# A change to a kernel

A Trainium2 kernel in raw Bass. Each change is traced through the code before it is run; then its result is given, and at the end why.

## The inputs

From the reference program:

~~~python
D_MODEL = 1024
BATCH = 1
SEQ = 256
DEPTH = 4
DEC_BATCH = 8
DEC_SEQ = 8
PAST_LEN = 2048
PAGE_SIZE = 128
N_MIXERS = 3
LAYER_MIXER = tuple(i % N_MIXERS for i in range(DEPTH))
N_RWKV = LAYER_MIXER.count(0)
N_MLA = LAYER_MIXER.count(1)
N_GDN = LAYER_MIXER.count(2)
N_VRES = max(N_RWKV - 1, 0)
NORM_EPS = 1e-6
RW_N = 64
RW_H = D_MODEL // RW_N
RW_DECAY_LORA = 64
RW_A_LORA = 64
RW_V_LORA = 32
RW_G_LORA = 160
RW_LNX_EPS = 64e-5
MLA_H = 16
MLA_NOPE = 64
MLA_ROPE = 32
MLA_V = 64
MLA_Q_LORA = 512
MLA_KV_LORA = 256
MLA_SCALE = (MLA_NOPE + MLA_ROPE) ** -0.5
ROPE_THETA = 10000.0
Q_BLOCK = 128
GDN_QK_H = 8
GDN_V_H = 16
GDN_DK = 128
GDN_DV = 128
GDN_QK_DIM = GDN_QK_H * GDN_DK
GDN_V_DIM = GDN_V_H * GDN_DV
GDN_CONV_DIM = 2 * GDN_QK_DIM + GDN_V_DIM
GDN_IN = GDN_CONV_DIM + GDN_V_DIM + 2 * GDN_V_H
GDN_CONV = 4
GDN_CHUNK = 64
D_FF = 2816
FFN_CONV = 3
kernel_name = 'hybrid_rwkv7_mla_gdn_convffn_step'
~~~

The reference program's inputs, by name, type and shape:

~~~text
x_prompt: float32 [1, 256, 1024]
x_sample: float32 [8, 8, 1024]
state_rwkv_wkv: float32 [2, 8, 16, 64, 64]
state_rwkv_shift: float32 [2, 8, 1024]
cache_mla_latent: float32 [1, 160, 128, 256]
cache_mla_krope: float32 [1, 160, 128, 32]
state_gdn_S: float32 [1, 8, 16, 128, 128]
state_gdn_conv: float32 [1, 8, 3, 4096]
state_ffn_conv: float32 [4, 8, 2, 5632]
page_table: int32 [8, 16]
norm_w: float32 [4, 4, 1024]
rw_mu: float32 [2, 6, 1024]
rw_wrkv: float32 [2, 3, 1024, 1024]
rw_w0: float32 [2, 1024]
rw_w1: float32 [2, 1024, 64]
rw_w2: float32 [2, 64, 1024]
rw_a0: float32 [2, 1024]
rw_a1: float32 [2, 1024, 64]
rw_a2: float32 [2, 64, 1024]
rw_v0: float32 [1, 1024]
rw_v1: float32 [1, 1024, 32]
rw_v2: float32 [1, 32, 1024]
rw_g1: float32 [2, 1024, 160]
rw_g2: float32 [2, 160, 1024]
rw_kk: float32 [2, 1024]
rw_ka: float32 [2, 1024]
rw_rk: float32 [2, 16, 64]
rw_lnx_w: float32 [2, 1024]
rw_lnx_b: float32 [2, 1024]
rw_wo: float32 [2, 1024, 1024]
mla_w_in: float32 [1, 1024, 800]
mla_q_norm: float32 [1, 512]
mla_kv_norm: float32 [1, 256]
mla_w_qb: float32 [1, 512, 1536]
mla_w_uk: float32 [1, 256, 16, 64]
mla_w_uv: float32 [1, 256, 16, 64]
mla_wo: float32 [1, 1024, 1024]
gdn_w_in: float32 [1, 1024, 6176]
gdn_conv_w: float32 [1, 4, 4096]
gdn_a_log: float32 [1, 16]
gdn_dt_bias: float32 [1, 16]
gdn_norm_w: float32 [1, 128]
gdn_wo: float32 [1, 2048, 1024]
ffn_w_up: float32 [4, 1024, 5632]
ffn_conv_w: float32 [4, 3, 5632]
ffn_conv_b: float32 [4, 5632]
ffn_w_down: float32 [4, 2816, 1024]
~~~

## The kernel

This version passes the check below. Parts that the changes do not touch are left out, as marked.

~~~python
from contextlib import ExitStack
import numpy as np
import concourse.bass as bass
from concourse import mybir
F32 = mybir.dt.float32
I32 = mybir.dt.int32
ALU = mybir.AluOpType
ACT = mybir.ActivationFunctionType
AX = mybir.AxisListType
P = 128
D, SEQ, DEC, STEPS = 1024, 256, 8, 8
DEPTH, DFF = 4, 2816
# ... lines 13 to 22 left out
PAGE, PAGES, LAT, ROPE = 128, 16, 256, 32
POOL = 160
MH, NOPE = 16, 64
# ... lines 26 to 28 left out
def constants():
    i = np.arange(P)
    cols = {}
    cols["ident"] = np.eye(P)
# ... lines 33 to 41 left out
    cols["group4"] = (i[:, None] // 32) == np.arange(4)[None, :]
# ... lines 43 to 62 left out
    pos = np.concatenate([np.arange(SEQ), np.tile(PAGE * PAGES + np.arange(8), 8)]).astype(np.float32)
# ... lines 64 to 72 left out
    for mla in (False, True):
        at, out, off = {}, [], 0
        for k, v in cols.items():
            if (k in ("swap", "spread", "group4", "causal", "causal8", "cos", "sin")) == mla:
# ... lines 77 to 92 left out
SHARED = {
# ... lines 94 to 105 left out
    "sample_attention_products": "turn_done score_done sp_done s_values ol_done",
# ... lines 107 to 120 left out
    "prompt_attention_copies": "p_exp pt po",
    "sample_attention_copies": "c_turned_a s_exp sp_turned ol_turned",
# ... lines 123 to 151 left out
    "sample_softmax": "c_turned s_gmax s_masked s_maxr s_max sp_turned_d s_sum s_rec s_out",
# ... lines 153 to 162 left out
    def to(self, name, step, n=1):
        sem = SEMAPHORE_OF.get(name, name)
        self.count[sem] = self.count.get(sem, 0) + n
        self.found[name, step] = self.count[sem]
        return self.sem(sem), n
    def at(self, name, step):
        return self.sem(SEMAPHORE_OF.get(name, name)), (self.values[name, step] if self.values else 1)
def build(nc, io, values, layers=DEPTH):
    ctx = ExitStack()
    with ctx:
        sig = Signals(nc, ctx, values)
        to, at = sig.to, sig.at
        def sb(name, shape, dt=F32):
            return ctx.enter_context(nc.sbuf_tensor(name, shape, dt))
        psum = [ctx.enter_context(nc.psum_tensor(f"bank{b}", [P, 512], F32)) for b in range(8)]
# ... lines 178 to 191 left out
        SMALL = sb("small", [P, 1936])
        PG = sb("pages", [1, DEC * PAGES], I32)
# ... lines 194 to 215 left out
        ident, ones, onesB = const("ident"), const("ones"), const("onesB")
# ... lines 217 to 221 left out
        def add_weight(key, w, k, n0, n1, k0=0):
# ... lines 223 to 225 left out
        def add_rows(key, parts, p0=0):
# ... lines 227 to 288 left out
        def bank(pe, key, *read_by, which=None):
            b = banks["ring"][banks["n"] % len(banks["ring"])] if which is None else which
            banks["n"] += which is None
            for step in banks["free"][b]:
                pe.wait_ge(*at(*step))
            banks["free"][b] = read_by
            banks["of"][key] = b
            return psum[b][:, :]
        def of(key):
            return psum[banks["of"][key]][:, :]
        def mm(pe, out, lhsT, rhs, first, last):
            return pe.matmul(out, lhsT, rhs, start=first, stop=last, skip_group_check=True)
        def turn_half(pe, out, ap, hs):
            return mm(pe, out, ap, ident[hs, hs], True, True)
# ... lines 303 to 458 left out
        def sums_before(key):
            if key[0] == "gwo":
                i = 2 * key[1] + key[2]
                return ("g_gated", (1, (2, 4, 7)[i])) if i < 3 else weight_used[("gwo",) + divmod(i - 3, 2)]
# ... lines 463 to 596 left out
        def tap_bank(l, n):
            return psum[taps["banks", l][n % 2]][:, 0:336]
# ... lines 599 to 621 left out
        def pe_ffn(pe, l):
# ... lines 623 to 633 left out
            for n, (c, half, j, m) in enumerate(order):
                if n < 4:
                    continue
                if n // 2 in FASTS:
                    if j == 0:
                        pe_fast_up(pe, l, c, half)
                    continue
# ... lines 641 to 657 left out
        def pe_tails(pe, l):
            for g, (first, n) in enumerate([(0, 4), (4, 3)]):
                ps = bank(pe, ("tail", l, g), ("tail_rows", (l, g)))
                for i in range(first, first + n):
# ... lines 662 to 664 left out
                    ins = pe.transpose(ps[0:b - a, (i - first) * P:(i - first + 1) * P], TAIL[:, a:b], ident)
# ... lines 666 to 905 left out
        def pe_prologue(pe):
            pe.wait_ge(*at("const_in", 0))
            for g in range(6):
                half, t = divmod(g, 3)
# ... lines 910 to 912 left out
                for i in range(4):
                    c = (4 * half + i) * P
                    ins = pe.transpose(ps[:, i * P:i * P + n], stage_x[0:n, t, c:c + P], ident[0:n, 0:n])
# ... lines 916 to 918 left out
            for i in range(EARLY):
                pe.transpose(ps[:, i * P:i * P + P], stage_par[:, i, :], ident)
            pe.transpose(ps[:, EARLY * P:EARLY * P + P], stage_shift, ident).then_inc(*to("pro_turned", 6))
        def dve_prologue(dve):
            dve.memset(EB[:, 0:1], EPS)
            dve.memset(EB[:, 1:2], LNX_EPS).then_inc(*to("eps", 0))
            for g in range(6):
                half, t = divmod(g, 3)
# ... lines 927 to 947 left out
        def pe_late_states(pe):
            pe.wait_ge(*at("late_in", 0))
            for g, (what, tiles) in enumerate(late):
                ps = bank(pe, ("late", g), ("late_copied", g))
                for n, tile in enumerate(tiles):
                    src, r = late_tile(*tile)
                    ins = pe.transpose(ps[:, n * P:n * P + r], src, ident[0:r, 0:r])
# ... lines 955 to 972 left out
        def pe_final(pe):
            q = 4 * layers - 1
            for g in range(6):
                t, half = divmod(g, 2)
                n = P if t < 2 else 64
                ps = bank(pe, ("y", g), ("y_rows", g))
                for i in range(4):
# ... lines 980 to 982 left out
                    ins = pe.transpose(ps[0:n, i * P:(i + 1) * P], X[:, m, t * P:t * P + n], ident)
                ins.then_inc(*to("y_turned", g))
        def act_final(act):
            for g in range(6):
                t, half = divmod(g, 2)
# ... lines 988 to 1024 left out
        def pe_rwkv(pe, l):
# ... lines 1026 to 1031 left out
            pe.transpose(ps[0:72, 0:P], SHO, ident).then_inc(*to("shift_turned", l))
# ... lines 1033 to 1238 left out
        def dve_rwkv(dve, l):
# ... lines 1240 to 1303 left out
            for b in (B7, BR):
                part = block(b)[:, :, SEQ:NT].rearrange("p m (b s) -> p m b s", b=DEC)
                ins = dve.tensor_tensor(part, part, GE[:, :, 4:12].unsqueeze(3).broadcast_to([P, MT, DEC, 8]), ALU.subtract)
# ... lines 1307 to 1393 left out
        def chunk_part(k):
            return divmod(k, 3)
# ... lines 1396 to 1406 left out
        def pe_pair_in(pe, l, j):
            pe.wait_ge(*at(f"sin{j}", (l, j)))
            ps = bank(pe, ("sin", l, j), ("m0", (l, j)))
            for g in range(4):
                ins = pe.transpose(ps[:, g * P:(g + 1) * P], SIN[j][:, g, :], ident)
# ... lines 1412 to 1420 left out
        def pe_pair_out(pe, l, j):
            ps = bank(pe, ("sout", l, j), ("sout", (l, j)))
            pe.wait_ge(*at("m_new", (l, j)))
            for g in range(4):
                ins = pe.transpose(ps[:, g * P:(g + 1) * P], M0[j % 4][:, g * P:(g + 1) * P], ident)
# ... lines 1426 to 1429 left out
        def dve_pair_in(dve, l, j):
            dve.wait_ge(*at("sin_turned", (l, j)))
            dve.tensor_tensor(by_batch(M0[j % 4]), by_batch(of(("sin", l, j))),
                              GE[:, j, 4:12].unsqueeze(2).broadcast_to([P, DEC, 64]), ALU.mult).then_inc(*to("m0", (l, j)))
        def dve_pair_read(dve, l, j):
            dve.wait_ge(*at("z_done", (l, j)))
            dve.tensor_tensor(ZB[j % 2].rearrange("p u (a c) -> p (u a) c", c=16),
                              of(("z", l, j))[:, 0:256].rearrange("p (a c) -> p a c", c=16),
                              const("zmask").unsqueeze(1).broadcast_to([P, 16, 16]), ALU.mult).then_inc(*to("z", (l, j)))
# ... lines 1439 to 1455 left out
        def pool_first_level(pool, l, n):
            un = unit_of(n, l)
            pool.wait_ge(*at("am", (l, n, 3)))
            pool.tensor_tensor(un["off"], un["am"][:, :, 0:64], const("hlev0").unsqueeze(1).broadcast_to([P, 4, 64]),
                               ALU.mult).then_inc(*to("off", (l, n, 0)))
        def pool_rwkv_chunks(pool, l):
            pool.wait_ge(*at("prepared", (l, 7)))
            half = const("half")
            def by_half(dst, src):
                return pool.tensor_tensor(dst.rearrange("p c (h t) -> p c h t", h=2),
                                          src.unsqueeze(2).broadcast_to([P, src.shape[1], 2, 64]),
                                          half.unsqueeze(1).unsqueeze(3).broadcast_to([P, src.shape[1], 2, 64]), ALU.mult)
# ... lines 1468 to 1470 left out
            def values(j):
# ... lines 1472 to 1474 left out
                pool.tensor_tensor(VM[j % 2], unit_of(8 + j // 4)["tv"][:, j % 4, 0:64].unsqueeze(1).broadcast_to([P, DEC, 64]),
                                   const("batch8").unsqueeze(2).broadcast_to([P, DEC, 64]), ALU.mult).then_inc(*to("vm", (l, j)))
# ... lines 1477 to 1632 left out
        def pe_rwkv_samples(pe, l):
            i2 = const("i2")
            def updates(j):
                s, el = divmod(j, 4)
# ... lines 1637 to 1644 left out
            for j in range(8):
                s, el = divmod(j, 4)
# ... lines 1647 to 1752 left out
        def dve_chunk_in(dve, l, n, el):
# ... lines 1754 to 1757 left out
            dve.tensor_tensor(unit_of(n)["am"][:, el, :].rearrange("p (x n) -> p x n", x=2),
                              of(("am", l, n, el))[:, 0:256].rearrange("p (x n) -> p x n", x=2),
                              const("amask_" + batch(n)[0]).unsqueeze(1).broadcast_to([P, 2, P]), ALU.mult)\
               .then_inc(*to("am", (l, n, el)))
        def dve_level(dve, l, n, lev):
            idb = const("i2").unsqueeze(1).broadcast_to([P, 4, 64])
# ... lines 1764 to 1777 left out
        def dve_level_product(dve, l, n, lev):
            un = unit_of(n, l)
            dve.wait_ge(*at("pmm", (l, n, lev)))
            dve.tensor_tensor(un["p"], of(("p", l, n, lev))[:, 0:256].rearrange("p (a b) -> p a b", a=4),
                              const(f"low{lev}").unsqueeze(1).broadcast_to([P, 4, 64]), ALU.mult).then_inc(*to("p", (l, n, lev)))
# ... lines 1783 to 1826 left out
        def dve_rwkv_samples(dve, l):
# ... lines 1828 to 1835 left out
            for j in range(8):
# ... lines 1837 to 1843 left out
                dve.tensor_tensor(SAM[j % 2], of(("sa", l, "s", j))[:, 0:64].unsqueeze(1).broadcast_to([P, DEC, 64]),
                                  const("batch8").unsqueeze(2).broadcast_to([P, DEC, 64]), ALU.mult).then_inc(*to("sam", (l, j)))
# ... lines 1846 to 1937 left out
        def pe_gdn(pe, l):
# ... lines 1939 to 1950 left out
            def turn_rows():
                for g, (first, n) in enumerate([(0, 4), (4, 3)]):
                    ps = bank(pe, ("gtail", g), ("gtail_rows", g))
                    for i in range(first, first + n):
# ... lines 1955 to 1957 left out
                        ins = pe.transpose(ps[0:b - a, (i - first) * P:(i - first + 1) * P], TAILG[:, a:b], ident)
# ... lines 1959 to 1961 left out
                for k, row in enumerate((0, 3, 4)):
                    for c in range(5):
                        for x, hs in enumerate(sides):
                            o = (5 * k + c) * 8
                            mm(pe, ps[hs, o:o + 8], MID[:, row, c * 64:c * 64 + 64], ident[:, x:16:2], True, True)\
# ... lines 1967 to 2024 left out
        def pe_gdn_in(pe, l, n):
# ... lines 2026 to 2036 left out
            if n < 8:
                ps = bank(pe, ("eg", n), ("g_eg", n))
                for x in range(2):
                    h = 2 * n + x
                    ins = mm(pe, ps[:, x * SEQ:x * SEQ + SEQ], ident[:, h:h + 1].broadcast_to([P, P]), MID[:, 3, 0:SEQ], True, True)
                ins.then_inc(*to("eg_done", n))
            for key, src in (("vt", OV), ("kq", None), ("kt", KD)):
                ps = bank(pe, (key, n), (key, n) if src else ("kq_read", n))
                for el in range(4):
                    i, c = g_block(n, el)
                    out = ps[:, el * P:el * P + P]
                    if src:
                        ins = pe.transpose(out, src[i][:, c].rearrange("p x t -> p (x t)"), ident)
# ... lines 2050 to 2089 left out
        def pe_gdn_norm(pe, s, i, which=None):
            ps = bank(pe, ("gn", s, i), ("gn_ln", (s, i)), which=which)
# ... lines 2092 to 2094 left out
        def pe_gdn_decayed(pe, i):
# ... lines 2096 to 2098 left out
            for x in range(2):
                h = 2 * i + x
                ins = mm(pe, ps[:, 0:256].rearrange("p (k x t) -> p k x t", k=2, x=2)[:, :, x, :], ident[:, h:h + 1].broadcast_to([P, P]),
                         MID[:, 2, 0:P].rearrange("p (k t) -> p k t", k=2), True, True)
            ins.then_inc(*to("kqe_done", i))
        def pe_gdn_samples(pe, l):
            def read(i, x):
                h = 2 * i + x
                ps = bank(pe, ("gks", h), ("gs_ot", h), which=h % 4)
# ... lines 2108 to 2112 left out
            turn = {"n": 0}
            def ring(key, *read_by):
                turn["n"] += 1
                return bank(pe, key, *read_by, which=4 + turn["n"] % 4)
            for x in range(2):
                read(0, x)
            for i in range(8):
# ... lines 2120 to 2130 left out
                if i:
                    pe_gdn_norm(pe, 1, i - 1, which=4 + (turn["n"] + 1) % 4)
                    turn["n"] += 1
                if i < 2:
                    pe_gdn_norm(pe, 0, 6 + i, which=4 + (turn["n"] + 1) % 4)
                    turn["n"] += 1
# ... lines 2137 to 2151 left out
                pe.transpose(ps[:, 0:P], OT[i % 2], ident).then_inc(*to("got_done", i))
            pe_gdn_norm(pe, 1, 7, which=4 + (turn["n"] + 1) % 4)
# ... lines 2154 to 2353 left out
        def dve_gdn(dve, l):
# ... lines 2355 to 2418 left out
            dve.tensor_tensor(R(4)[:, 0:SEQ].rearrange("p (c t) -> p c t", c=4),
                              pr[:, :, 63:64].broadcast_to([16, 4, 64]), pr, ALU.subtract)
            sm = sample(R(3)[:, SEQ:NT])
            dve.tensor_tensor(sample(R(4)[:, SEQ:NT]), sm[:, :, 7:8].broadcast_to([16, DEC, 8]), sm, ALU.subtract)\
# ... lines 2423 to 2433 left out
            dve.tensor_copy(GSEL, ident[:, 0:16].unsqueeze(2).broadcast_to([P, GH, 64])).then_inc(*to("g_sel", 0))
# ... lines 2435 to 2468 left out
        def dve_gdn_in(dve, l, members):
# ... lines 2470 to 2478 left out
            for n in members:
# ... lines 2480 to 2491 left out
                dve.tensor_tensor(un["aq"], un["aq"], mask.unsqueeze(1).broadcast_to([P, 4, 64]), ALU.mult).then_inc(*to("g_aq", n))
                if n < 8:
# ... lines 2494 to 2496 left out
                    dve.tensor_tensor(EQ[n % 4][:, :, 64:SEQ], EQ[n % 4][:, :, 64:SEQ],
                                      GQ[:, n, 64:SEQ].unsqueeze(1).broadcast_to([P, 2, 192]), ALU.mult).then_inc(*to("qg", n))
# ... lines 2499 to 2518 left out
        def dve_gdn_decayed(dve, i):
# ... lines 2520 to 2522 left out
            dve.tensor_tensor(GQ[:, i, 0:P].rearrange("p (x t) -> p x t", x=2), ps[:, 0],
                              GQ[:, i, SEQ:NT].unsqueeze(1).broadcast_to([P, 2, 64]), ALU.mult)
# ... lines 2525 to 2532 left out
        def dve_gdn_samples(dve, l):
            def scale_states(i):
                h = 2 * i
                dve.wait_ge(*at("gks_done", h))
                for g in range(2):
                    part = SGS[h % NSTATE][g]
                    dve.tensor_tensor(part, part, GLS[:, h, 4 * g:4 * g + 4].unsqueeze(2).broadcast_to([P, 4, P]), ALU.mult)\
# ... lines 2540 to 2565 left out
        def pool_gdn(pool, l):
# ... lines 2567 to 2580 left out
            def key_query_mask(h):
                i, x = divmod(h, 2)
# ... lines 2583 to 2596 left out
            for i in range(8):
# ... lines 2598 to 2601 left out
                pool.tensor_tensor(KGM[i % 2], GUNIT[n % 4]["kg"][:, el, :].unsqueeze(1).broadcast_to([P, DEC, P]),
                                   const("batch8").unsqueeze(2).broadcast_to([P, DEC, P]), ALU.mult).then_inc(*to("kgm", i))
# ... lines 2604 to 2610 left out
            for i in range(1, 8):
                half_sums(pool, ("gwo",) + divmod(i, 2), POOL_SUM)
# ... lines 2613 to 2618 left out
        def mla_const(name, a=0, b=None):
            off, n = MLA_CONST_AT[name]
            return CM[:, off + a:off + (n if b is None else b)]
# ... lines 2622 to 2625 left out
        OLS = arena(o_qn, 2, MH, 64)
# ... lines 2627 to 2629 left out
        CTOK = take(3, LAT + ROPE)
# ... lines 2631 to 2634 left out
        UKT = take(8, LAT)
        PSB = arena(o_r1, PAGE * PAGES + 64)
        OL = arena(o_r1 + PAGE * PAGES + 64, LAT)
# ... lines 2638 to 2642 left out
        PTS = arena(o_r2, 17, P)
        PGS = take(2, PAGES, LAT)
        h_pages = H[:, :, :].rearrange("p m t -> p (m t)").rearrange("p (j c) -> p j c", c=LAT)
        PGR = take(2, PAGES * ROPE)
        last_pages = take(6, LAT)
        KNM = PGS[:, 1].rearrange("p j c -> p (j c)").rearrange("p (h t) -> p h t", h=MH)
# ... lines 2649 to 2651 left out
        QNS = SMALL[:, 0:1024].rearrange("p (h t) -> p h t", h=MH)
        CTB = [halves[1][:, 0:1024], SMALL[:, 0:1024]]
        RTB = [halves[0][:, 0:512], SMALL[:, 1024:1536]]
        MSUM = SMALL[:, 1584:1616].rearrange("p (n h) -> p n h", n=2)
        MREC = SMALL[:, 1616:1648].rearrange("p (n h) -> p n h", n=2)
        MMAX = SMALL[:, 1548:1560].rearrange("p (s n) -> p s n", s=3)
        SMX, SSM, SNM, SRC = SMALL[:, 1560:1565], SMALL[:, 1568:1573], SMALL[:, 1576:1578], SMALL[:, 1580:1582]
        mq = 4
        NPAST = PAGE * PAGES
        min_tiles = [(m // 2, m % 2) for m in range(6)]
        def page_rows(b, j):
            if b % 3 < 2:
                return PGS[:, b % 3, j, :]
            return h_pages[:, j, :] if j < 10 else last_pages[:, j - 10, :]
        def mla_events():
            yield "turn", 0
            for n in range(4 * DEC):
                b, g = divmod(n, 4)
                if g or n == 0:
                    yield "turn", n + 1
                yield "score", n
                if g == 1:
                    if b:
                        yield "out", b - 1
                    yield "new", b
                if g == 3:
                    yield "weigh", b
                    yield "turn", n + 2
                    if b < DEC - 1:
                        yield "score", n + 1
                    yield "values", b
            yield "out", DEC - 1
        def mla_order():
            done = set()
            for kind, n in mla_events():
                if (kind, n) in done or kind == "turn" and n >= 4 * DEC:
                    continue
                done.add((kind, n))
                yield kind, n
        def sp_pages(sp, b):
            if b == 0:
                sp.wait_ge(*at("rstd", mq))
                sp.wait_ge(*at("pages_in", 0))
            pages = [sp.value_load(PG[0:1, i:i + 1], min_val=0, max_val=POOL - 1)
                     for i in range(b * PAGES, (b + 1) * PAGES)]
            if b == 1:
                sp.wait_ge(*at("ps_done", MH - 1))
            if b == 2:
                sp.wait_ge(*at("ot_done", 3))
            if b >= 3:
                sp.wait_ge(*at("s_values", b - 3))
# ... lines 2703 to 2708 stand in the diff
                           lambda i, k: ws[i // 2][:, k * 256 + i % 2 * P:k * 256 + i % 2 * P + P],
                           lambda i: ("min_done", i))
            for c in range(2):
                weight_used[("min", c)] = ("min_done", 2 * c + 1)
            for m in range(4, 7):
                key = ("min", m // 2)
                w = W[:, weight(pe, key), :]
                ps = bank(pe, ("min", m), ("min_raw", m))
                for k in range(MT):
                    if m < 6:
                        lhsT = w[:, k * 256 + (m % 2) * P:k * 256 + (m % 2) * P + P]
                    else:
                        lhsT = w[:, k * P:k * P + P]
                    ins = mm(pe, ps[:, 0:NT], lhsT, H[:, k, :], k == 0, k == 7)
                ins.then_inc(*to("min_done", m))
                weight_used[key] = ("min_done", m)
                if m == 4:
                    ps = bank(pe, ("ln", "q"), ("mla_ln", "q"))
                    for i in range(4):
                        pe.wait_ge(*at("mla_sq", i))
                        mm(pe, ps[:, 0:NT], ones, SQ[:, i % 4, :], i == 0, i == 3).then_inc(*to("mla_summed", i))
            for c in range(4):
                w = W[:, weight(pe, ("qb", c)), :]
                for j in range(3):
                    ps = bank(pe, ("q", c, j), ("q_raw", (c, j)))
                    for k in range(4):
                        if c == 0 and j == 0:
                            pe.wait_ge(*at("cq", k))
                        lhsT = w[:, k * 384 + j * P:k * 384 + j * P + P]
                        ins = mm(pe, ps[:, 0:NT], lhsT, CQ[:, k, :], k == 0, k == 3)
                    ins.then_inc(*to("q_done", (c, j)))
                weight_used[("qb", c)] = ("q_done", (c, 2))
                if c == 0:
                    ps = bank(pe, ("ln", "c"), ("mla_ln", "c"))
                    for m in range(4, 6):
                        pe.wait_ge(*at("mla_sq", m))
                        mm(pe, ps[:, 0:NT], ones, SQ[:, m % 4, :], m == 4, m == 5).then_inc(*to("mla_summed", m))
                    ps = bank(pe, ("swap", "k"), ("rot_s", "k"))
                    pe.wait_ge(*at("const_mla", 0))
                    pe.wait_ge(*at("min_raw", 6))
                    mm(pe, ps[:, 0:NT], mla_const("swap"), KR, True, True).then_inc(*to("swapped", "k"))
            for c in range(4):
                ps = bank(pe, ("swap", c), ("rot_s", c))
                pe.wait_ge(*at("q_raw", (c, 2)))
                mm(pe, ps[:, 0:NT], mla_const("swap"), QR[:, c, :], True, True).then_inc(*to("swapped", c))
            w = W[:, weight(pe, ("uk",)), :]
            for g in range(4):
                ps = bank(pe, ("kn", g), ("kn", g))
                for j in range(2):
                    a = 2 * g + j
                    for ct in range(2):
# ... lines 2760 to 2764 left out
            for g in range(4):
                ps = bank(pe, ("ukt", g), ("ukt", g))
                for j in range(2):
                    for ct in range(2):
                        a = 2 * g + j
                        ins = pe.transpose(ps[:, j * 256 + ct * P:j * 256 + ct * P + P],
                                           w[:, ct * D + a * P:ct * D + a * P + P], ident)
                ins.then_inc(*to("ukt_done", g))
            weight_used[("uk",)] = ("ukt_done", 3)
            for t in range(3):
                n = P if t < 2 else 64
                ps = bank(pe, ("ctok", t), ("ctok", t))
                for ct in range(2):
                    pe.transpose(ps[0:n, ct * P:ct * P + P], LT[:, ct, t * P:t * P + n], ident)
                if t == 0:
                    pe.wait_ge(*at("rot", "k"))
                pe.transpose(ps[0:n, 256:288], KR[0:32, t * P:t * P + n], ident[0:32, 0:32]).then_inc(*to("ctok_done", t))
# ... lines 2782 to 2800 left out
            for g in range(2):
                ps = bank(pe, ("qrs", g), ("qrs", g))
                if g == 0:
                    for c in range(4):
                        pe.wait_ge(*at("rot", c))
                for j in range(2):
                    slot = 2 * g + j
                    sel = mla_const("spread", P * slot, P * slot + P)
                    ins = mm(pe, ps[:, j * 256:j * 256 + 256], sel, QR[:, :, SEQ:NT], True, True)
                ins.then_inc(*to("qrs_done", g))
            for i in range(MH + 5):
                if i < MH:
                    h = i
                    ps = bank(pe, ("ps", h), ("p_exp", h), which=h % 3)
                    if h == 0:
                        pe.wait_ge(*at("kn", 3))
                        pe.wait_ge(*at("krm", 0))
                    for qb, cols in ((0, slice(0, P)), (1, slice(P, 384))):
                        qs = slice(qb * P, qb * P + P)
                        ks = slice(0, P * (qb + 1))
                        mm(pe, ps[:, cols], QN[:, h // 2, qs], KNM[:, h, ks], True, False)
                        ins = mm(pe, ps[:, cols], QR[:, h // 4, qs], KRM[:, h % 4, ks], False, True)
                    ins.then_inc(*to("ps_done", h))
                if 2 <= i < MH + 2:
                    h = i - 2
                    ps = bank(pe, ("pt", h), ("pt", h), which=3 + h % 2)
                    pe.wait_ge(*at("p_exp", h))
                    for j in range(3):
                        ins = pe.transpose(ps[:, j * P:j * P + P], PPR[:, h % 3, j * P:j * P + P], ident)
                    ins.then_inc(*to("pt_done", h))
                if 3 <= i < MH + 3:
                    h = i - 3
                    g, o = h // 4, (h % 4) * 64
                    if h % 4 == 0:
                        ps_v = bank(pe, ("po", g), ("p_norm", g), which=5 + g % 2)
                    if h == 0:
                        pe.wait_ge(*at("vtok", (1, 1)))
                    pe.wait_ge(*at("pt", h))
                    v = [VTOK[:, t, h * 64:h * 64 + 64] for t in range(2)]
                    mm(pe, ps_v[:, o:o + 64], PTP[:, h % 2, 0:P], v[0], True, True)
                    mm(pe, ps_v[:, 256 + o:320 + o], PTP[:, h % 2, P:SEQ], v[0], True, False)
                    mm(pe, ps_v[:, 256 + o:320 + o], PTP[:, h % 2, SEQ:384], v[1], False, True).then_inc(*to("po_done", h))
                if i >= 8 and i % 4 == 0:
                    g = i // 4 - 2
                    ps = bank(pe, ("ot", g), ("po", g), which=7)
                    pe.wait_ge(*at("p_norm", g))
                    for j in range(2):
                        for qb in range(2):
                            ins = pe.transpose(ps[:, j * SEQ + qb * P:j * SEQ + qb * P + P],
                                               OTB[g % 2][:, qb * SEQ + j * P:qb * SEQ + j * P + P], ident)
                    ins.then_inc(*to("ot_done", g))
# ... lines 2852 to 2858 stand in the diff
            for kind, n in mla_order():
                b, g = divmod(n, 4) if kind in ("turn", "score") else (n, 0)
                cT = CTB[n % 2]
                if kind == "turn":
                    if g == 0:
                        pe.wait_ge(*at(f"page{b % 3}", b))
                        pe.wait_ge(*at(f"rope{b % 2}", b))
                    for ct in range(2):
                        ps = moving_bank(("turn", n, ct), ("c_turned_a" if ct == 0 else "c_turned", (n, ct)))
# ... lines 2868 to 2877 stand in the diff
                    pe.wait_ge(*at("c_turned", (n, 2)))
                    mm(pe, ps, QRS[:, b, :], RTB[n % 2], False, True).then_inc(*to("score_done", (b, g)))
                elif kind == "new":
                    ps = bank(pe, ("score", b, 4), ("s_exp", (b, 4)), which=4)
                    for ct in range(2):
# ... lines 2883 to 2888 stand in the diff
                        if g < 4:
                            for j in range(4):
                                k = 4 * g + j
                                ins = pe.transpose(ps[:, j * P:j * P + P], PSB[:, k * P:k * P + P], ident)
# ... lines 2893 to 2905 stand in the diff
                    for ct in range(2):
                        ins = pe.transpose(ps[:, ct * P:ct * P + P], OL[:, ct * P:ct * P + P], ident)
                    ins.then_inc(*to("ol_done", b))
            ps = bank(pe, ("vs", 0), ("vs", 0))
            pe.wait_ge(*at("ol_turned", 7))
            w = W[:, where[("uv",)] % NS, :]
            for h in range(MH):
                rows = slice(64 * (h % 2), 64 * (h % 2) + 64)
                for ct in range(2):
                    ins = mm(pe, ps[rows, (h // 2) * 64:(h // 2) * 64 + 64], w[:, ct * D + h * 64:ct * D + h * 64 + 64],
                             OLS[:, ct, h, :], ct == 0, ct == 1)
            ins.then_inc(*to("vs_done", 0))
            weight_used[("uv",)] = ("vs_done", 0)
            pe_out(pe, mq + 1, [[("wo", l, c)] for c in range(4)], 8, lambda n: [("po", n // 2), ("vs", 0)], lambda n: VT[:, n, :])
            pe_norm(pe, mq + 1)
        def sp_name(g):
            return "sp_turned" if g % 2 == 0 else "sp_turned_d"
        def act_mla(act, l):
            act.dma_start(CM, io["const_mla"]).then_inc(*to("const_mla", 0, 16))
            act_pre_norm(act, mq)
            def rstd_of(name, r, count):
                act.activation(r[:, 0, :], of(("ln", name))[:, 0:NT], ACT.Ln, bias=EB[:, 0:1], scale=1.0 / count)\
                   .then_inc(*to("mla_ln", name))
                act.wait_ge(*at("mla_ln", name))
                act.activation(r[:, 1, :], r[:, 0, :], ACT.Exp, scale=-0.5).then_inc(*to("mla_rstd", name))
            for m in range(6):
                act.wait_ge(*at("min_raw", m))
                act_square(act, m, CQ[:, m, :] if m < 4 else LT[:, m - 4, :], ("mla_sq", m),
                           lambda n: ("mla_summed", n), count=6)
                if m == 3:
                    act.wait_ge(*at("mla_summed", 3))
                    rstd_of("q", RQ, 512)
            for c in range(4):
                for j in range(3):
                    act.wait_ge(*at("q_done", (c, j)))
                    if j < 2:
                        a = 2 * c + j
                        if a == 0:
                            act.wait_ge(*at("kn_zero", 0))
                        for half in range(2):
                            hs = slice(64 * half, 64 * half + 64)
                            act.activation(QNS[hs, 2 * a + half, :], of(("q", c, j))[hs, SEQ:NT], ACT.Copy)
                    dst = QN[:, 2 * c + j, :] if j < 2 else QR[:, c, :]
                    act.activation(dst, of(("q", c, j))[:, 0:NT], ACT.Copy).then_inc(*to("q_raw", (c, j)))
                if c == 0:
                    act.wait_ge(*at("mla_summed", 5))
                    rstd_of("c", PS, 256)
            for g in range(4):
                act.wait_ge(*at("kn_done", g))
                for half in range(2):
# ... lines 2956 to 2963 left out
            for t in range(3):
                n = P if t < 2 else 64
                act.wait_ge(*at("ctok_done", t))
                act.activation(CTOK[0:n, t, :], of(("ctok", t))[0:n, 0:288], ACT.Copy).then_inc(*to("ctok", t))
            act.wait_ge(*at("ctok", 2))
            for part, (a, b) in enumerate(((0, LAT), (LAT, LAT + ROPE))):
                name = ("mla_latent", "mla_krope")[part]
                act.dma_start(io["p_" + name][0, 0].rearrange("(c t) f -> t c f", c=2), CTOK[:, 0:2, a:b])\
                   .then_inc(*to("mla_stored", l, 16))
                act.dma_start(io["s_" + name][0].rearrange("b s f -> (b s) f"), CTOK[0:64, 2, a:b])\
# ... lines 2974 to 2980 left out
            for g in range(4):
                act.wait_ge(*at("ql_done", g))
                src = of(("ql", g)).rearrange("p (c h b s) -> p c h b s", h=4, c=2, b=DEC)
                for ct in range(2):
                    dst = QLS[:, ct].rearrange("p b (h s) -> p h b s", h=MH)[:, 4 * g:4 * g + 4]
                    ins = act.activation(dst, src[:, ct], ACT.Copy)
                ins.then_inc(*to("ql", g))
            for g in range(2):
                act.wait_ge(*at("qrs_done", g))
                for j in range(2):
                    dst = QRS.rearrange("p b (h s) -> p h b s", h=MH)[:, 2 * g + j::4]
# ... lines 2992 to 2994 left out
            for i in range(MH + 5):
                if i < MH:
# ... lines 2997 to 3004 left out
                if 2 <= i < MH + 2:
# ... lines 3006 to 3009 left out
                    act.activation(PTP[:, h % 2, :], of(("pt", h))[:, 0:384], ACT.Copy).then_inc(*to("pt", h))
# ... lines 3011 to 3015 left out
            for kind, n in mla_order():
                if kind == "turn":
                    act.wait_ge(*at("turn_done", (n, 0)))
                    if n >= 2:
                        act.wait_ge(*at("score_done", divmod(n - 2, 4)))
                    act.activation(CTB[n % 2][:, 0:512], of(("turn", n, 0)), ACT.Copy).then_inc(*to("c_turned_a", (n, 0)))
                elif kind == "weigh":
                    b = n
                    act.wait_ge(*at("s_max", b))
                    for g in range(5):
# ... lines 3026 to 3029 left out
                        act.activation(PSB[:, g * 512:g * 512 + w], of(("score", b, g))[:, 0:w], ACT.Exp, bias=SNM[:, 1:2],
                                       scale=SCALE, accum_out=SSM[:, g:g + 1]).then_inc(*to("s_exp", (b, g)))
                elif kind == "values":
                    b = n
                    for g in (0, 2, 4):
                        act.wait_ge(*at("sp_done", (b, g)))
                        if b:
                            act.wait_ge(*at("s_values", b - 1))
                        if g < 4:
                            act.activation(PTS[:, 4 * g:4 * g + 4, :].rearrange("p a t -> p (a t)"), of(("sp", b, g)), ACT.Copy)\
                               .then_inc(*to("sp_turned", (b, g)))
                        else:
                            act.activation(PTS[0:64, 16, :], of(("sp", b, g))[0:64, 0:P], ACT.Copy).then_inc(*to("sp_turned", (b, g)))
                elif kind == "out":
# ... lines 3044 to 3046 left out
                    act.activation(dst, of(("ol", b))[:, 0:LAT].rearrange("p (c h s) -> p c h s", c=2, h=MH), ACT.Copy)\
# ... lines 3048 to 3051 left out
        def dve_mla(dve, l):
# ... lines 3053 to 3056 left out
            def scaled(x, weight_column, r, done):
                dve.scalar_tensor_tensor(out=x, in0=x, scalar=weight_column, in1=r[:, 1, :], op0=ALU.mult, op1=ALU.mult)\
                   .then_inc(*to(*done))
            dve.wait_ge(*at("rstd", mq))
            for m in range(5):
                raw(m)
            dve.wait_ge(*at("mla_rstd", "q"))
            for m in range(4):
                scaled(CQ[:, m, :], par("mla_q_norm", m), RQ, ("cq", m))
            for m in range(5, 7):
                raw(m)
            dve.wait_ge(*at("mla_rstd", "c"))
            for m in range(2):
                scaled(LT[:, m, :], par("mla_kv_norm", m), PS, ("c", m))
            for n, key in enumerate(("k", 0, 1, 2, 3)):
                x = KR if key == "k" else QR[:, key, :]
                if n == 0:
                    dve.wait_ge(*at("const_mla", 0))
                dve.wait_ge(*at("swapped", key))
                if n >= 2:
                    dve.wait_ge(*at("rot", (None, "k", 0, 1, 2)[n - 1]))
                dve.tensor_tensor(RT[:, n % 2, :], of(("swap", key))[:, 0:NT], mla_const("sin"), ALU.mult).then_inc(*to("rot_s", key))
                dve.tensor_tensor(x, x, mla_const("cos"), ALU.mult).then_inc(*to("rot_c", key))
                dve.wait_ge(*at("rot_c", key))
                dve.tensor_tensor(x, x, RT[:, n % 2, :], ALU.add).then_inc(*to("rot", key))
            causal = mla_const("causal")
            for i in range(MH + 4):
                if i < MH:
                    h = i
                    dve.wait_ge(*at("ps_done", h))
                    ps = of(("ps", h))
                    diag = ps[:, 0:512].rearrange("p (a t) -> p a t", a=4)[:, 0:3:2, :]
                    dve.tensor_tensor(diag, diag, causal.unsqueeze(1).broadcast_to([P, 2, P]), ALU.add).then_inc(*to("p_masked", h))
                    dve.wait_ge(*at("p_masked", h))
                    if h >= 3:
                        dve.wait_ge(*at("p_exp", h - 3))
                    s = h % 3
                    dve.tensor_reduce(MMAX[:, s, 0:1], ps[:, 0:P], AX.X, ALU.max)
                    dve.tensor_reduce(MMAX[:, s, 1:2], ps[:, P:384], AX.X, ALU.max).then_inc(*to("p_maxr", h))
                    dve.wait_ge(*at("p_maxr", h))
                    dve.tensor_scalar(MMAX[:, s, 2:4], MMAX[:, s, 0:2], -SCALE, None, ALU.mult).then_inc(*to("p_max", h))
                if i >= 7 and i % 4 == 3:
                    g = i // 4 - 1
                    dve.wait_ge(*at("p_exp", 4 * g + 3))
                    dve.reciprocal(MREC[:, :, 4 * g:4 * g + 4], MSUM[:, :, 4 * g:4 * g + 4]).then_inc(*to("p_rec", g))
                    dve.wait_ge(*at("p_rec", g))
                    dve.wait_ge(*at("po_done", 4 * g + 3))
                    if g >= 2:
                        dve.wait_ge(*at("ot_done", g - 2))
                    dve.tensor_tensor(OTB[g % 2].rearrange("p (n h v) -> p n h v", n=2, h=4),
                                      of(("po", g)).rearrange("p (n h v) -> p n h v", n=2, h=4),
                                      MREC[:, :, 4 * g:4 * g + 4].unsqueeze(3).broadcast_to([P, 2, 4, 64]), ALU.mult)\
                       .then_inc(*to("p_norm", g))
            causal8 = mla_const("causal8")
            for kind, n in mla_order():
                if kind == "turn":
                    if n >= 2:
                        dve.wait_ge(*at("score_done", divmod(n - 2, 4)))
                    dve.wait_ge(*at("turn_done", (n, 1)))
# ... lines 3116 to 3122 stand in the diff
                    b, g = divmod(n, 4)
                    dve.wait_ge(*at("score_done", (b, g)))
                    if b and g == 0:
                        dve.wait_ge(*at("s_maxr", b - 1))
                    dve.tensor_reduce(SMX[:, g:g + 1], of(("score", b, g)), AX.X, ALU.max).then_inc(*to("s_gmax", (b, g)))
                elif kind == "new":
                    b = n
                    ps = of(("score", b, 4))[:, 0:64]
                    dve.wait_ge(*at("score_done", (b, 4)))
                    dve.tensor_tensor(ps, ps, causal8[:, 56 - 8 * b:120 - 8 * b], ALU.add).then_inc(*to("s_masked", b))
                    dve.wait_ge(*at("s_masked", b))
                    dve.tensor_reduce(SMX[:, 4:5], ps, AX.X, ALU.max).then_inc(*to("s_gmax", (b, 4)))
                elif kind == "weigh":
                    b = n
                    dve.wait_ge(*at("s_gmax", (b, 3)))
                    if b:
                        dve.wait_ge(*at("s_exp", (b - 1, 4)))
                    dve.tensor_reduce(SNM[:, 0:1], SMX, AX.X, ALU.max).then_inc(*to("s_maxr", b))
                    dve.wait_ge(*at("s_maxr", b))
                    dve.tensor_scalar(SNM[:, 1:2], SNM[:, 0:1], -SCALE, None, ALU.mult).then_inc(*to("s_max", b))
                elif kind == "values":
                    b = n
                    for g in (1, 3):
                        dve.wait_ge(*at("sp_done", (b, g)))
                        if b:
                            dve.wait_ge(*at("s_values", b - 1))
                        dve.tensor_copy(PTS[:, 4 * g:4 * g + 4, :].rearrange("p a t -> p (a t)"), of(("sp", b, g)))\
                           .then_inc(*to("sp_turned_d", (b, g)))
                    dve.wait_ge(*at("s_exp", (b, 4)))
                    if b:
                        dve.wait_ge(*at("s_out", b - 1))
                    dve.tensor_reduce(SRC[:, 0:1], SSM, AX.X, ALU.add).then_inc(*to("s_sum", b))
                    dve.wait_ge(*at("s_sum", b))
                    dve.reciprocal(SRC[:, 1:2], SRC[:, 0:1]).then_inc(*to("s_rec", b))
                    dve.wait_ge(*at("s_rec", b))
                    dve.wait_ge(*at("s_values", b))
                    if b:
                        dve.wait_ge(*at("ol_done", b - 1))
                    dve.tensor_scalar(OL, of(("so", b))[:, 0:LAT], SRC[:, 1:2], None, ALU.mult).then_inc(*to("s_out", b))
            dve_post_norm(dve, mq + 1)
        def pool_mla(pool, l):
            pool.wait_ge(*at("rstd", mq))
            pool.memset(QNS, 0.0)
            pool.memset(KNM, 0.0).then_inc(*to("kn_zero", 0))
            pool.wait_ge(*at("rot", "k"))
            pool.tensor_tensor(KRM, KR[:, 0:SEQ].unsqueeze(1).broadcast_to([P, 4, SEQ]),
                               mla_const("group4").unsqueeze(2).broadcast_to([P, 4, SEQ]), ALU.mult).then_inc(*to("krm", 0))
            pool.wait_ge(*at("pages_in", 0))
            for b in range(DEC):
                if b >= 2:
                    pool.wait_ge(*at("turn_done", (4 * (b - 2) + 3, 2)))
                for j in range(PAGES):
                    i = b * PAGES + j
                    page = pool.value_load(PG[0:1, i:i + 1], min_val=0, max_val=POOL - 1)
                    pool.dma_start(PGR[:, b % 2, j * ROPE:(j + 1) * ROPE], io["cache_mla_krope"][0][bass.ds(page, 1), :, :]
# ... lines 3178 to 3238 left out
OUTPUTS = [("y_prompt", (1, SEQ, D)), ("y_sample", (DEC, STEPS, D)),
           ("p_rwkv_wkv", (2, 1, 16, 64, 64)), ("p_rwkv_shift", (2, 1, D)), ("p_mla_latent", (1, 1, SEQ, LAT)),
           ("p_mla_krope", (1, 1, SEQ, ROPE)), ("p_gdn_S", (1, 1, GH, P, P)), ("p_gdn_conv", (1, 1, 3, 4096)),
           ("p_ffn_conv", (DEPTH, 1, 2, 2 * DFF)),
           ("s_rwkv_wkv", (2, DEC, 16, 64, 64)), ("s_rwkv_shift", (2, DEC, D)), ("s_mla_latent", (1, DEC, STEPS, LAT)),
# ... lines 3244 to 3266 left out
~~~

## The check

Each version is built for the chip and then run in the instruction-level simulator with its race detector on. The run must end, and the outputs must be finite and agree with the reference within bounds. A version can fail by a data race, a semaphore race, a deadlock, NaN or inf, wrong values, a read of memory that it has not written, or a refusal by the build. The simulator fills memory that was never written with NaN and refuses most reads of bytes that still belong to an earlier tile.

## Change 1, to the kernel above

~~~diff
--- before.py
+++ after.py
@@ -2703,6 +2703,7 @@
             for j, page in enumerate(pages):
                 sp.dma_start(page_rows(b, j), io["cache_mla_latent"][0][bass.ds(page, 1), :, :]
                              .rearrange("a p c -> (a p) c")).then_inc(*to(f"page{b % 3}", b, 16))
+        ROPE_AT = 384
         def pe_mla(pe, l):
             ws = [W[:, weight(pe, ("min", c)), :] for c in range(2)]
             pe_first_tiles(pe, mq, [(("min", m), ("min_raw", m)) for m in range(4)],
@@ -2852,7 +2853,8 @@
             moving = {"n": 0}
             def moving_bank(key, *read_by):
                 moving["n"] += 1
-                return bank(pe, key, *read_by, which=5 + moving["n"] % 3)
+                return bank(pe, key, *read_by, which=6 + moving["n"] % 2)
+            pe.wait_ge(*at("pt", MH - 1))
             pe.wait_ge(*at("ql", 3))
             pe.wait_ge(*at("qrs", 1))
             pe.wait_ge(*at("ctok", 2))
@@ -2868,10 +2870,11 @@
                         for j in range(4):
                             ins = pe.transpose(ps[:, j * P:j * P + P], page_rows(b, 4 * g + j)[:, ct * P:ct * P + P], ident)
                         ins.then_inc(*to("turn_done", (n, ct)))
-                    ps = moving_bank(("turn", n, 2), ("c_turned", (n, 2)))
-                    pe.transpose(ps[:, 0:P], PGR[:, b % 2, g * P:g * P + P], ident).then_inc(*to("turn_done", (n, 2)))
+                    if n:
+                        pe.wait_ge(*at("c_turned", (n - 1, 2)))
+                    pe.transpose(psum[4][:, ROPE_AT:ROPE_AT + P], PGR[:, b % 2, g * P:g * P + P], ident).then_inc(*to("turn_done", (n, 2)))
                 elif kind == "score":
-                    ps = bank(pe, ("score", b, g), ("s_exp", (b, g)), which=g)
+                    ps = bank(pe, ("score", b, g), ("s_exp", (b, g)), which=(0, 1, 2, 3, 5)[n % 5])
                     for ct in range(2):
                         pe.wait_ge(*at("c_turned_a" if ct == 0 else "c_turned", (n, ct)))
                         mm(pe, ps, QLS[:, ct, b, :], cT[:, ct * 512:ct * 512 + 512], ct == 0, False)
@@ -2883,6 +2886,7 @@
                         mm(pe, ps[:, 0:64], QLS[:, ct, b, :], LT[:, ct, SEQ:NT], ct == 0, False)
                     mm(pe, ps[:, 0:64], QRS[0:32, b, :], KR[0:32, SEQ:NT], False, True).then_inc(*to("score_done", (b, 4)))
                 elif kind == "values":
+                    so = None
                     for g in range(5):
                         ps = moving_bank(("sp", b, g), (sp_name(g), (b, g)))
                         pe.wait_ge(*at("s_exp", (b, g)))
@@ -2893,13 +2897,16 @@
                         else:
                             ins = pe.transpose(ps[0:64, 0:P], PSB[:, NPAST:NPAST + 64], ident)
                         ins.then_inc(*to("sp_done", (b, g)))
-                    ps = bank(pe, ("so", b), ("s_out", b), which=4)
-                    for k in range(PAGES):
-                        if k % 4 == 0:
-                            pe.wait_ge(*at(sp_name(k // 4), (b, k // 4)))
-                        mm(pe, ps[:, 0:LAT], PTS[:, k, :], page_rows(b, k), k == 0, False)
+                        if g == 0:
+                            continue
+                        if g == 1:
+                            pe.wait_ge(*at("s_exp", (b, 4)))
+                            so = bank(pe, ("so", b), ("s_out", b), which=4)
+                        pe.wait_ge(*at(sp_name(g - 1), (b, g - 1)))
+                        for k in range(4 * g - 4, 4 * g):
+                            mm(pe, so[:, 0:LAT], PTS[:, k, :], page_rows(b, k), k == 0, False)
                     pe.wait_ge(*at(sp_name(4), (b, 4)))
-                    mm(pe, ps[:, 0:LAT], PTS[0:64, 16, :], CTOK[0:64, 2, 0:LAT], False, True).then_inc(*to("s_values", b))
+                    mm(pe, so[:, 0:LAT], PTS[0:64, 16, :], CTOK[0:64, 2, 0:LAT], False, True).then_inc(*to("s_values", b))
                 elif kind == "out":
                     ps = moving_bank(("ol", b), ("ol_turned", b))
                     pe.wait_ge(*at("s_out", b))
@@ -3116,7 +3123,7 @@
                     dve.tensor_copy(CTB[n % 2][:, 512:1024], of(("turn", n, 1))).then_inc(*to("c_turned", (n, 1)))
                     dve.wait_ge(*at("turn_done", (n, 2)))
                     dve.tensor_tensor(RTB[n % 2].rearrange("p (j t) -> p j t", j=4),
-                                      of(("turn", n, 2))[:, 0:P].unsqueeze(1).broadcast_to([P, 4, P]),
+                                      psum[4][:, ROPE_AT:ROPE_AT + P].unsqueeze(1).broadcast_to([P, 4, P]),
                                       mla_const("group4").unsqueeze(2).broadcast_to([P, 4, P]), ALU.mult)\
                        .then_inc(*to("c_turned", (n, 2)))
                 elif kind == "score":
~~~

### Trace

1. The hunks, in order.
 - `ROPE_AT = 384`: a column offset, in fp32 elements, inside a PSUM bank.
 - `moving_bank` rotates over banks 6 and 7 in place of 5, 6, 7. A wait on `("pt", MH - 1)` is added before the sample loop.
 - In `turn`, the rope transpose leaves the moving banks for `psum[4][:, 384:512]`. It is guarded by a wait on `c_turned (n-1, 2)`, and registers no reader through `bank()`.
 - Score banks become `(0, 1, 2, 3, 5)[n % 5]`.
 - In `values`, the `so` matmuls (bank 4, columns 0:256) are interleaved one group behind the `sp` transposes, with an extra wait on `s_exp (b, 4)`.
 - On VectorE, the `RTB` product reads `psum[4][:, 384:512]`.

2. Event order from `mla_order`: turn 0, turn 1, score 0, turn 2, score 1, new 0, turn 3, score 2, turn 4, score 3, weigh 0, turn 5, score 4, values 0, turn 6, score 5, out 0, new 1, turn 7, score 6, and so on. At the end come turn 31, score 30, score 31, weigh 7, values 7, out 7. TensorE, ScalarE and VectorE follow this order.

3. Score banks. n = 0..3 take banks 0..3, n = 4 takes 5, n = 5 takes 0, and n = 31 takes 1. Reuse goes through `bank()`. Score 5 waits `s_exp (0, 0)`, and weigh 0 stands before score 5 in the order of TensorE, ScalarE and VectorE. Score 4 enters bank 5, last held by `("po", 2)` and released by `p_norm`. The key remains `("score", b, g)`, so ACT's and VectorE's `of(...)` find the new bank. Closed.

4. Moving banks. Turn 0 takes 7 then 6, and each later turn takes both. Turn n, ct 0 waits for a copy of turn n-1, which itself needs only `score_done` of n-3, already issued by PE. In `values 0`, sp 0..4 alternate over the two banks; sp 2 waits `sp_turned (0, 0)`, an ACT copy that needs only `sp_done`. Bank 7's earlier `ot` is released by `("po", 3)`, and bank 6's `po` by `p_norm`. No cycle appears.

5. Could the new wait on `c_turned (n-1, 2)` deadlock? For turn 1 VectorE needs only turn 0's transposes. For turn 5 it needs `c_turned (4, 2)`, which needs `score_done (0, 2)` and turn 4, both earlier on PE. For turn 31 it needs `c_turned (30, 2)`, likewise earlier. `c_turned` shares one semaphore with other names, but the printed `sample_softmax` increments in this phase come from VectorE in program order. No cycle here either.

6. The rope bytes themselves. The write at turn n follows the read of turn n-1 through that wait, and the read follows `turn_done (n, 2)`. The first write follows the last `pt` copy out of bank 4 (h = 15, bank 3 + 1) through the added wait. Shape [128, 128], fp32, columns 384..511 fit the 512-column bank. `("new")` uses 0:64 and `so` 0:256, so no byte is shared.

7. Accumulation bits. A rope transpose with `start` clears the bits of all bank 4. Are any groups open then? The `new` group is three consecutive matmuls, and the `so` group lies wholly inside `values`, whose interleaved transposes go to banks 6 and 7. No group in bank 4 straddles a turn. The data of finished groups survives, since only the bits are cleared.

8. The interleaved `so`. `PTS` groups 0..3 are each preceded by `sp_name(g - 1)` waits: g = 1 uses k 0..3 after `sp_turned (b, 0)`, and g = 4 uses k 12..15 after `sp_turned_d (b, 3)`. The final matmul waits `sp_turned (b, 4)`. `k == 0` still starts the group. `PTS` overwrites still wait `s_values (b-1)`. Values are intact.

9. Does anything order two engines on bank 4 as a bank, not as bytes? The Trainium skill's page on PSUM says that accesses by two different engines to one bank and 32-partition quadrant collide even on disjoint columns, and that hardware does not arbitrate: the guard must be by bank and quadrant. All accesses here span 128 partitions, or all the quadrants.

10. First trip. PE issues turn 2's rope transpose into bank 4, then score 1, then `new 0`. `bank(pe, ("score", 0, 4), ..., which=4)` waits only for bank 4's recorded reader, the old `pt`. Score 1 waits `c_turned_a (1, 0)`, `c_turned (1, 1)` and `c_turned (1, 2)`. Neither waits `c_turned (2, 2)`. VectorE meanwhile runs turn 2's `RTB` product from `psum[4][:, 384:512]` after `score_done (0, 0)` and two `turn_done` waits. So the matmuls of `new 0` into columns 0:64 and VectorE's read at 384:512 are unordered in one bank.

11. Next, `new 0` on VectorE: `dve.tensor_tensor(ps, ps, causal8...)` reads and writes bank 4 columns 0:64, followed by a reduce. PE's turn 3 waits only `c_turned (2, 2)`, which precedes that mask on VectorE. PE can therefore write columns 384:512 during the mask. Turn 3's eight earlier transposes wait for moving-bank copies of turn 2, which also precede the mask. Nothing closes this pair.

12. Middle trip. ACT's `ACT.Exp` of `("score", 0, 4)` in weigh 0 reads bank 4; PE's turn 5 writes rope into bank 4 after `c_turned (4, 2)` alone, and VectorE's turn 5 reads it. `s_exp (0, 4)` is awaited by PE only in `values`. After `values 0`, VectorE's `dve.tensor_scalar(OL, of(("so", b))...)` reads bank 4 while PE reaches turn 6, whose guard `c_turned (5, 2)` was met before `s_out`. The same pairs recur for later b while turns remain.

13. Did the removed code guard this? The old rope transpose used `moving_bank(("turn", n, 2), ...)`, a bank among 5, 6, 7, with its reader recorded in `banks["free"]`. Bank 4 held only `new` and `so`, each waiting for the other's reader. The change removed that whole-bank discipline for the rope part.

14. After the loop, `vs` comes from the ring; bank 4's recorded reader is `s_out (7)`, later on VectorE than the last `c_turned (31, 2)`. That end is covered.

15. Weighing. Data flow, accumulation bits and wait graph all hold, so wrong values, hangs and refusals look unlikely. The remaining fault is unordered access by PE, VectorE and ACT to bank 4, first `new 0` against turn 2's `RTB` read, then turn 3's transpose against the causal mask. A race check that works by bank should report it; one that compares bytes only would let the version through. The forecast is a PSUM bank conflict, reported as a data race.

Verdict before the run: it fails with a data race (chance of passing: 30 in 100).

### Result

The version failed with a data race.

~~~text
PsumBankConflict: PSUM bank conflict (core 0): DVE READ(bank4) and the earlier PE WRITE(bank4) both use PSUM bank 4, partitions 0-31, and nothing orders them: the earlier instruction is PE instruction #3884 and engine DVE is only synchronized with PE instructions through #3879.
Prior Instruction I-5455 :  PE Matmult out=[dt.float32@bank4_set:[[512, 128], [1, 64]]] in=[dt.float32@arena_set+2108:[[30942, 128], [1, 64]], dt.float32@arena_set+7356:[[30942, 128], [1, 128]]] start_tensor_calc=False stop_tensor_calc=False tile_size=(128, 128) tile_position=(0, 0) 
Current Instruction I-29128 : DVE TensorTensor wait:S[sample_attention_products]>=10 out=[dt.float32@post_scaled_set:[[640, 128], [1, 512]]] in=[dt.float32@bank4_set+384:[[512, 128], [0, 4], [1, 128]], dt.float32@arena_set+640:[[30942, 128], [1, 4], [0, 128]]] op=AluOpType.mult  update:S[sample_softmax]++1
~~~

## Trying a fix

Step 10 found it: count 10 is `turn_done (2, 2)`, PE #3879; score 1 takes #3880 to #3882, so I-5455, #3884, is `new 0`'s `ct` 1 matmul, and I-29128 the `RTB` read. Bank-wide waits must also close steps 11 and 12; `bank()`'s `s_exp` would deadlock turn 3.

~~~diff
--- before.py
+++ after.py
@@ -2873,4 +2873,10 @@
                     if n:
                         pe.wait_ge(*at("c_turned", (n - 1, 2)))
+                    if g == 3:
+                        pe.wait_ge(*at("s_gmax", (b, 4)))
+                    if b and g == 1:
+                        pe.wait_ge(*at("s_exp", (b - 1, 4)))
+                    if b and g == 2:
+                        pe.wait_ge(*at("s_out", b - 1))
                     pe.transpose(psum[4][:, ROPE_AT:ROPE_AT + P], PGR[:, b % 2, g * P:g * P + P], ident).then_inc(*to("turn_done", (n, 2)))
                 elif kind == "score":
@@ -2882,4 +2888,5 @@
                     mm(pe, ps, QRS[:, b, :], RTB[n % 2], False, True).then_inc(*to("score_done", (b, g)))
                 elif kind == "new":
+                    pe.wait_ge(*at("c_turned", (4 * b + 2, 2)))
                     ps = bank(pe, ("score", b, 4), ("s_exp", (b, 4)), which=4)
                     for ct in range(2):
@@ -2902,4 +2909,5 @@
                         if g == 1:
                             pe.wait_ge(*at("s_exp", (b, 4)))
+                            pe.wait_ge(*at("c_turned", (min(4 * b + 5, 4 * DEC - 1), 2)))
                             so = bank(pe, ("so", b), ("s_out", b), which=4)
                         pe.wait_ge(*at(sp_name(g - 1), (b, g - 1)))
~~~

Both `new` and `so` now follow the latest rope read, and rope writes follow the mask's reduction, ACT's exponential or the `OL` read. ACT's exponential follows turn 4b+4's read through `s_max`. Each added wait names an event earlier in `mla_order`, so no cycle should arise. Masked scores survive the rope transposes, which clear only bits. The remaining risk is a deadlock through left-out lines or a second conflict hidden by the first; passing is likely. Chance of passing: 85 in 100.

The patched version passed the check.

The run confirms that the waits order bank 4 to the checker's satisfaction and raise no deadlock or wrong value; the patched version was not run on a chip. The patch cures the fault and keeps the rope in bank 4. It gives up the overlap of rope writes with the mask, ACT's exponential and the `OL` read, and that of the `new` and first `so` matmuls with the `RTB` read. At b = 7 the wait before `so` repeats one made in score 31. No run tested the waits singly.

## Why change 1 failed

The rule that decides the case is the Trainium skill's PSUM page: accesses of two engines are kept apart by bank and quadrant, whatever the columns. Before the change the rope's reader was recorded by `bank()`, so a later writer of its moving bank waited for it. By that page an overlap on the chip raises `PSUM_COLLISION` and mostly spoils the read. Whether the two accesses do overlap on a chip was not run.

The trace in hindsight. Step 10 decided it and named the reported pair; step 9 supplied the rule. Step 4 is false for some turns: "Turn n, ct 0 waits for a copy of turn n-1". Turns 0 to 5 use the moving banks 12 times and `values 0` five times, so turn 6's ct 0 is use 18, bank 6, last held by sp 3 (use 16); it waits for `sp_turned_d (0, 3)`. The finding of no cycle is unaffected. Step 11 is false on one point: the turn 2 copy that turn 3's ct 0 waits for is ACT's `c_turned_a (2, 0)`, and nothing orders it before VectorE's mask; the pair stays open all the same. The result settles step 15's doubt: the checker reported accesses to disjoint columns of one bank, and its message names the bank and partitions 0-31, not bytes. The further pairs in steps 11 and 12 were not reported; the patched version orders them with waits on `s_gmax`, `s_exp` and `s_out`. Its waits on `c_turned` order the reported pair and one that the trace does not name: the first four `so` matmuls of `values` b against the `RTB` read of turn 4b+5.

To carry over. When a change parks a tile in spare columns of a PSUM bank through a direct `psum[...]` access, check that every other engine's access to that bank in the same 32-partition quadrants is ordered with it, since disjoint columns give no protection and the bank helper knows no reader that was not recorded.
